# A change to a kernel

A Trainium2 kernel in raw Bass. Each change is traced through the code before it is run; then its result is given, and at the end why.

## The inputs

From the reference program:

~~~python
D_MODEL = 1024
BATCH = 1
SEQ = 1024
DEPTH = 1
DEC_BATCH = 8
DEC_SEQ = 16
PAST_LEN = 128
CHUNK = 64
N_META = 16
QBLOCK = 128
H_A = 4
DK_A = 32
DV_A = 64
GATE_RANK = 16
GATE_TAU = 16.0
H_B = 4
DH_B = 64
CONV_W = 4
H_C = 8
HKV_C = 2
DH_C = 64
H_IDX = 4
D_IDX = 32
TOPK_KEYS = 256
N_EXPERTS = 16
N_GROUPS = 4
TOPK_GROUPS = 1
TOP_K = 2
D_EXPERT = 256
W_A = H_A * DV_A
W_B = H_B * DH_B
W_C = H_C * DH_C
D_MIX = W_A + W_B + W_C
LN_EPS = 1e-5
ALPHA = (2 * DEPTH) ** 0.25
BETA = (8 * DEPTH) ** -0.25
_SPLITS = (
    ('a_q', H_A * DK_A), ('a_k', H_A * DK_A), ('a_v', W_A), ('a_g', GATE_RANK), ('a_r', W_A),
    ('b_qk', 2 * W_B), ('b_v', W_B), ('b_i', H_B), ('b_f', H_B), ('b_o', W_B),
    ('c_q', W_C), ('c_k', HKV_C * DH_C), ('c_v', HKV_C * DH_C),
    ('c_qi', H_IDX * D_IDX), ('c_w', H_IDX), ('c_ki', D_IDX),
)
D_IN = sum(n for _, n in _SPLITS)
kernel_name = 'hybrid_gla_mlstm_dsa_moe_stream_step'
~~~

The reference program's inputs, by name, type and shape:

~~~text
x_prompt: float32 [1, 1024, 1024]
x_sample: float32 [8, 16, 1024]
cache_k: float32 [1, 8, 128, 2, 64]
cache_v: float32 [1, 8, 128, 2, 64]
cache_kidx: float32 [1, 8, 128, 32]
state_gla: float32 [1, 8, 4, 32, 64]
state_mlstm_c: float32 [1, 8, 4, 64, 64]
state_mlstm_n: float32 [1, 8, 4, 64]
state_mlstm_m: float32 [1, 8, 4]
state_conv: float32 [1, 8, 3, 512]
meta_tokens: float32 [16, 1024]
ln_in_g: float32 [1024]
ln_in_b: float32 [1024]
w_in: float32 [1, 1024, 2748]
b_in: float32 [1, 2748]
w_gla_gate: float32 [1, 16, 128]
b_gla_gate: float32 [1, 128]
g_gla_norm: float32 [1, 256]
conv_w: float32 [1, 4, 512]
conv_b: float32 [1, 512]
b_forget: float32 [1, 4]
g_mlstm_norm: float32 [1, 256]
w_out: float32 [1, 1024, 1024]
ln1_g: float32 [1, 1024]
ln1_b: float32 [1, 1024]
w_router: float32 [1024, 16]
b_router: float32 [16]
w_gate: float32 [1, 16, 1024, 256]
w_up: float32 [1, 16, 1024, 256]
w_down: float32 [1, 16, 256, 1024]
ln2_g: float32 [1, 1024]
ln2_b: float32 [1, 1024]
~~~

## The kernel

This version passes the check below. Parts that the changes do not touch are left out, as marked.

~~~python
from contextlib import ExitStack
import concourse.bass as bass
import numpy as np
from concourse import mybir
F32 = mybir.dt.float32
I32 = mybir.dt.int32
U32 = mybir.dt.uint32
BF16 = mybir.dt.bfloat16
ALU = mybir.AluOpType
ACT = mybir.ActivationFunctionType
AX = mybir.AxisListType
ds = bass.ds
P = 128
D = 1024
KD = D // P
SEQ, NSEQ, SLEN, META = 1024, 8, 16, 16
NT = SEQ // P
# ... lines 18 to 21 left out
ALL = TOK + META
PROMPT = META + SEQ
PAST = 128
# ... lines 25 to 28 left out
TOPK_P, TOPK_S = 256, (PAST + SLEN) // 4
# ... lines 30 to 35 left out
TINY = float(np.finfo(np.float32).tiny)
# ... lines 37 to 39 left out
F_QI, F_KI, F_AQ, F_AK, F_BQ, F_BK, F_CQ, F_CK = 0, 1, 2, 3, 4, 6, 8, 12
FM = 13
UNIT = 64
# ... lines 43 to 58 left out
    def link(self, ins):
        self.k += 1
        ins.then_inc(self.sem, 1)
        self.eng.wait_ge(self.sem, self.base + self.k)
# ... lines 63 to 90 left out
def phase_norm_in(nc, m, d):
    with ExitStack() as ctx:
# ... lines 93 to 105 left out
        last = slice(2 * TG, 3 * TG)
# ... lines 107 to 204 left out
            def _(pe):
                def turn(t):
                    rows = rows_of(t)
                    pe.wait_ge(normal_ready, t + 1)
                    for b in range(2):
                        if t >= 2:
                            pe.wait_ge((low_copied, high_copied)[b], t - 1)
                        for k in range(4):
                            mm = nc.tensor.transpose(pT[2 * (t % 2) + b][:, k, 0:rows], x[0:rows, t, (4 * b + k) * P:(4 * b + k + 1) * P],
                                                     cols(m, "ident")[0:rows, 0:rows])
                        mm.then_inc(turned, 1)
                def tokens(t):
                    if t == 0:
                        pe.wait_ge(wtm_last_in, 32)
                    pe.wait_ge(low_copied, t + 1)
                    pe.wait_ge(high_copied, t + 1)
                    if t >= 4:
                        pe.wait_ge(tm_done, t - 3)
                    for k in range(KD):
                        mm = nc.tensor.matmul(pK[t % 4][:, 0:TG], m.hT[:, k, place(t):place(t) + P], m.wtm[:, k, last],
                                              start=k == 0, stop=k == KD - 1)
                    mm.then_inc(tm_ready, 1)
                pe.wait_ge(consts_in, 16)
                turn(0)
                for t in range(1, TT + 1):
                    turn(t)
                    tokens(t - 1)
SK = 2 * P
NK = [META + P * (t + 1) for t in range(NT)] + [SK]
KEY_AT = [sum(NK[:t]) for t in range(TT + 1)]
LATE = (NT - 2, NT - 1)
EXTRA = 4
SCORE_AT = [sum(NK[s] for s in range(t) if (s in LATE) == (t in LATE)) for t in range(TT)] + [
    sum(NK[t] for t in range(TT) if t not in LATE) + EXTRA]
def spans_of(n):
    parts = -(-n // 512)
    width = -(-n // parts // 16) * 16
    return [(a, min(a + width, n)) for a in range(0, n, width)]
def key_spans(t):
    return spans_of(NK[t]) if t < NT else [(0, SK)]
def q_cols(t):
    return slice(META + P * t, META + P * t + P)
def score_of(m, score, t, a, b):
    buf = m.late_score if t in LATE else score
    return buf[:, SCORE_AT[t] + a:SCORE_AT[t] + b]
def key_bias(nc, own, m, t, taken):
    N, at = NK[t], KEY_AT[t]
    if taken is None:
        own.link(nc.vector.memset(m.bias[:, at:at + N], 0.0))
    else:
        own.link(nc.vector.tensor_scalar(m.bias[:, at:at + N], taken, TAKEN, NEG, ALU.not_equal, ALU.mult))
    if t < NT:
        own.link(nc.vector.memset(m.bias[0:64, at + N - 64:at + N], NEG))
    else:
        own.link(nc.vector.tensor_tensor(m.bias[:, at + P:at + N], m.bias[:, at + P:at + N], cols(m, "otherseq"), ALU.add))
def rows_to(sp, m, d, name, landed):
    c, width = {"k": (CK, 128), "v": (CV, 128), "kidx": (CI, DI)}[name]
    out = d["p_" + name]
    sp.dma_start(out[0:META, :], m.tm[0:META, MT, c:c + width]).then_inc(landed, 16)
    sp.dma_start(out[META:PROMPT, :].rearrange("(j p) c -> p j c", p=P), m.tm[:, 0:NT, c:c + width]).then_inc(landed, 16)
    sp.dma_start(d["s_" + name], m.tm[:, SAMPLE, c:c + width]).then_inc(landed, 16)
def phase_project(nc, m, d):
    with ExitStack() as ctx:
        sem = Semaphores(nc, "p2_")
        sem.made += [m.wtm_in, m.normal_out]
        m.bias = m.at("key_bias", [P, KEY_AT[TT]], m.END - TT * 1024 - BIAS_BYTES, BF16)
        al = Bump(m, "p2_", m.SCR, m.END - TT * 1024 - BIAS_BYTES)
        al.o += 2 * KD * P * 4
        w, score = m.wfm, al("score", [P, SCORE_AT[TT]])
        hist, up, wc = al("hist", [P, 4, NSEQ, 3]), al("up", [P, NSEQ, SLEN + 3]), al("wc", [P, 4, 5])
        last_p, last_s = al("last_p", [P, 4, 3]), al("last_s", [P, 4, NSEQ, 3])
        both = Bump(m, "p2_", al.o, al.o + 8192)
        relu = al("relu", [P, 4, 512])
        acc, part = both("acc", [P, ALL]), both("part", [P, PROMPT // 2 + P])
        al = Bump(m, "p2_", m.END - TT * 1024, m.END)
        m.late_score = al("late_score", [P, sum(NK[t] for t in LATE)])
        late_spare = al("late_spare", [P, NK[1]])
        bfm, top, one = cols(m, "bfm"), al("top", [P, 8]), al("one", [P, 1])
        chosen = [t for t in range(NT) if NK[t] > TOPK_P]
        cnt, need = al("cnt", [P, len(chosen)]), al("need", [P, len(chosen)])
# ... lines 285 to 290 stand in the diff
        ps = [ctx.enter_context(nc.psum_tensor(f"p2_{i}", [P, 512], F32)) for i in range(6)]
        w_in = [sem("w_in0"), sem("w_in1")]
        (ki_copied, kiC_in, fm_ready, fm_copied, tm_ready, tm_copied, bias_added, zeroed, qiz_ready,
         raw_ready, relu_ready, relu_used, dve_own, round_own, conv_in, pool_own, acc_ready, silu_ready, keys_scaled, conv_out, rows_ready, rows_copied,
         trial_ready, signs_ready) = (sem(n) for n in (
            "ki_copied kiC_in fm_ready fm_copied tm_ready tm_copied bias_added zeroed qiz_ready "
            "raw_ready relu_ready relu_used dve_own round_own conv_in pool_own acc_ready silu_ready keys_scaled conv_out rows_ready rows_copied "
            "trial_ready signs_ready").split())
        spans = [(0, 512), (512, 1024), (1024, ALL)]
        i_rows = lambda h: slice(DI * h, DI * h + DI)
        QUARTER = ALL // HI
        quarter = lambda j: slice(QUARTER * j, QUARTER * j + QUARTER)
        n_relu = HI * sum(len(key_spans(t)) for t in range(TT))
        others = [(t, g) for t in range(TT) for g in range(2)]
        order = []
        for t in range(TT):
            fill = 1 if t in (3, 5, 6, 7) else 0
            order += [("scores", t, 0)] + [("tokens", *x) for x in others[:fill]]
            others = others[fill:]
        order += [("tokens", MT, 0)] + [("tokens", *x) for x in others]
        groups = [(t, g) for kind, t, g in order if kind == "tokens"]
        uses = [("features", i) for i in range(6)]
        for kind, t, g in order:
            for i in range(HI * len(key_spans(t)) if kind == "scores" else 1):
                uses.append((kind, sum(1 for x in uses if x[0] == kind)))
        bank = {x: ps[i % 6] for i, x in enumerate(uses)}
        rows_of = lambda t: META if t == MT else P
        ctx.enter_context(sem)
        with nc.Block() as block:
            @block.sync
            def _(sp):
                sp.dma_start(kiC[:, :, :], d["kiT_cache"]).then_inc(kiC_in, 16)
                sp.wait_ge(m.normal_out, 16 * TT)
                sp.dma_start(hist[:, :, :, :], d["conv_hist"]).then_inc(conv_in, 16)
                sp.dma_start(wc[:, :, :], d["conv_wb"]).then_inc(conv_in, 16)
                with sp.Fori(1, FM // 2) as r:
                    for u in range(2):
                        sp.wait_ge(fm_ready, 6 * r + (3 * u - 3))
                        sp.dma_start(w[:, u, :, :], d["w_fm"][2 * r + u, :, :, :]).then_inc(w_in[u], 16)
                sp.wait_ge(fm_ready, 3 * FM - 6)
                sp.dma_start(w[:, 0, :, :], d["w_fm"][FM - 1, :, :, :]).then_inc(w_in[0], 16)
                sp.wait_ge(bias_added, len(groups))
                rows_to(sp, m, d, "v", m.rows_out)
                sp.wait_ge(acc_ready, 4)
                sp.dma_start(d["p_conv"].rearrange("c p j -> p c j"), last_p[:, :, :]).then_inc(conv_out, 16)
                sp.dma_start(d["s_conv"].rearrange("c p i j -> p c i j"), last_s[:, :, :, :]).then_inc(conv_out, 16)
                sp.wait_ge(conv_out, 32)
            @block.gpsimd
            def _(pool):
                nc.gpsimd.memset(qiz[:, :, :], 0.0).then_inc(zeroed, 1)
                pool.wait_ge(zeroed, 1)
                pool.wait_ge(fm_copied, 3)
                nc.gpsimd.tensor_copy(bass.AP(qiz, 0, [[NSEQ * P, P], [P + SLEN, NSEQ], [1, SLEN]]),
                                      m.fm[:, F_QI, PROMPT:ALL].rearrange("p (i t) -> p i t", t=SLEN)).then_inc(qiz_ready, 1)
                for n, (t, g) in enumerate(groups):
                    rows, c = rows_of(t), slice(g * TG, (g + 1) * TG) if t < MT else slice(0, TP)
                    pool.wait_ge(tm_copied, n + 1)
                    nc.gpsimd.tensor_tensor(m.tm[0:rows, t, c], m.tm[0:rows, t, c], m.btm[0:rows, c], ALU.add).then_inc(bias_added, 1)
                pool.wait_ge(conv_in, 32)
                pool.wait_ge(relu_used, n_relu)
                own = Chain(pool, pool_own)
                g = nc.gpsimd
                for c in range(4):
                    pool.wait_ge(fm_copied, 3 * (F_BQ + c) + 3)
                    if c:
                        pool.wait_ge(silu_ready, c)
                    u = m.fm[:, F_BQ + c, :]
                    us = u[:, PROMPT:ALL].rearrange("p (i t) -> p i t", i=NSEQ)
                    accs = acc[:, PROMPT:ALL].rearrange("p (i t) -> p i t", i=NSEQ)
                    tap = lambda j: wc[:, c, j:j + 1]
                    g.tensor_copy(last_p[:, c, :], u[:, PROMPT - 3:PROMPT])
                    g.tensor_copy(last_s[:, c, :, :], us[:, :, SLEN - 3:SLEN])
                    g.tensor_copy(up[:, :, 0:3], hist[:, c, :, :])
                    own.link(g.tensor_copy(up[:, :, 3:SLEN + 3], us))
                    g.tensor_scalar(acc[:, 0:PROMPT], u[:, 0:PROMPT], tap(3), tap(4), ALU.mult, ALU.add)
                    own.link(g.tensor_scalar(accs, up[:, :, 3:SLEN + 3], tap(3), tap(4), ALU.mult, ALU.add))
                    half = PROMPT // 2
                    parts = part[:, half:half + P].rearrange("p (i t) -> p i t", i=NSEQ)
                    for j in range(1, 4):
                        for x, y in ((j, half), (half, PROMPT)):
# ... lines 371 to 378 left out
            def _(pe):
                def tile(r, u, free):
                    if r:
                        pe.wait_ge(w_in[u], 16 * r)
                    for c, (a, b) in enumerate(spans):
# ... lines 384 to 446 left out
                for t in range(TT + 1):
                    if t >= 6:
                        pe.wait_ge(rows_copied, t - 5)
                    rows, stream = (P, q_cols(t)) if t < MT else (META, slice(0, META))
# ... lines 451 to 454 left out
            def _(act):
# ... lines 456 to 493 left out
                            n_raw += 1
                copies = [("tokens", n) for n in range(n_tm, len(groups))] + [("features", n) for n in range(6, 3 * FM)]
                done = 0
                def copy_to(last):
                    nonlocal done
                    while done < last:
                        kind, n = copies[done]
                        done += 1
                        if kind == "tokens":
                            token_copy(n)
                            continue
                        k, c = n // 3, n % 3
                        if c == 0 and k > F_BK and k % 2:
                            silu((k - F_BK - 1) // 2)
                        feature_copy(k, c)
                def silu(c):
                    act.wait_ge(acc_ready, c + 1)
                    nc.scalar.activation(m.fm[:, F_BQ + c, :], acc[:, :], ACT.Silu).then_inc(silu_ready, 1)
                for b in range(32):
                    act.wait_ge(trial_ready, b + 1)
                    for n, (i, t) in enumerate(by_act):
                        nc.scalar.activation(m.bias[:, KEY_AT[t]:KEY_AT[t] + NK[t]], score_of(m, score, t, 0, NK[t]), ACT.Sign, scale=-1.0,
                                             bias=trial[:, i:i + 1].bitcast(F32), accum_out=signs[:, n:n + 1]).then_inc(signs_ready, 1)
                    copy_to(3 * (b + 1) // 4)
                copy_to(len(groups) + 4)
                act.wait_ge(bias_added, len(groups))
                nc.scalar.activation(m.tm[:, 0:TT, AR:AR + 256], m.tm[:, 0:TT, AR:AR + 256], ACT.Silu)
                nc.scalar.activation(m.tm[:, 0:TT, BO:BO + 256], m.tm[:, 0:TT, BO:BO + 256], ACT.Sigmoid)
                copy_to(len(copies))
                silu(3)
                for t in range(TT + 1):
                    act.wait_ge(rows_ready, t + 1)
                    nc.scalar.copy(m.tm[0:rows_of(t), t, CK:CK + P + DI], ps[t % 6][0:rows_of(t), 0:P + DI]).then_inc(rows_copied, 1)
            @block.vector
            def _(dve):
                own = Chain(dve, dve_own)
                n_raw = 0
                def scores(t):
                    nonlocal n_raw
                    for a, b in key_spans(t):
                        for h in range(HI):
                            n_raw += 1
                            dve.wait_ge(relu_ready, n_raw)
                            r, out = relu[:, (n_raw - 1) % 4, 0:b - a], score_of(m, score, t, a, b)
                            if h == 0:
                                ins = nc.vector.tensor_scalar(out, r, m.tm[:, t, CW + h:CW + h + 1], None, ALU.mult)
                            else:
                                ins = nc.vector.scalar_tensor_tensor(out, r, m.tm[:, t, CW + h:CW + h + 1], out, ALU.mult, ALU.add)
                            ins.then_inc(relu_used, 1)
                            dve.wait_ge(relu_used, n_raw)
                    if t < NT:
                        own.link(nc.vector.memset(score_of(m, score, t, NK[t] - 64, NK[t])[0:64], NEG))
                    else:
                        own.link(nc.vector.memset(score[:, SCORE_AT[NT] + SK:SCORE_AT[TT]], 3e38))
                        new = score_of(m, score, NT, P, SK)
                        own.link(nc.vector.tensor_tensor(new, new, cols(m, "otherseq"), ALU.add))
                def count(limit, i, t, op=ALU.is_ge):
                    at = KEY_AT[t]
                    return nc.vector.tensor_scalar(m.bias[:, at:at + NK[t]], score_of(m, score, t, 0, NK[t]), limit, 0.0, op, ALU.add,
                                                   accum_out=cnt[:, i:i + 1])
                def enough(b, scale):
                    ins = nc.vector.tensor_scalar(step[:, 0:len(by_dve)], cnt[:, 0:len(by_dve)], float(TOPK_P), scale, ALU.is_ge, ALU.mult)
                    dve.wait_ge(signs_ready, len(by_act) * (b + 1))
                    for n, (i, t) in enumerate(by_act):
                        ins = nc.vector.tensor_scalar(step[:, i:i + 1], signs[:, n:n + 1], float(NK[t] - 2 * TOPK_P), scale, ALU.is_le, ALU.mult)
                    own.link(ins)
                def bit_search():
                    nc.vector.memset(trial[:, :], 0).then_inc(trial_ready, 1)
                    for i, t in by_dve:
                        ins = count(0.0, i, t)
                    own.link(ins)
                    enough(0, 1.0)
                    own.link(nc.vector.tensor_scalar(best[:, :], step[:, :], 1.0, None, ALU.subtract))
                    for b in range(31):
                        bit = cols(m, "bits")[:, b:b + 1].bitcast(I32)
                        nc.vector.tensor_tensor(trial[:, :], best[:, :], over(bit, [P, len(chosen)]), ALU.bitwise_xor).then_inc(trial_ready, 1)
                        dve.wait_ge(trial_ready, b + 2)
                        for i, t in by_dve:
                            ins = count(trial[:, i:i + 1].bitcast(F32), i, t)
                        own.link(ins)
# ... lines 574 to 581 stand in the diff
                        x, tmp = score_of(m, score, t, 0, NK[t]), place_of(t)
# ... lines 583 to 600 stand in the diff
                        own.link(nc.vector.tensor_tensor_scan(tmp, over(one[:, 0:1], [P, N]), tie, 0.0, ALU.mult, ALU.add))
                        own.link(nc.vector.scalar_tensor_tensor(tmp, tmp, need[:, i:i + 1], tie, ALU.is_le, ALU.mult))
                        own.link(nc.vector.scalar_tensor_tensor(tmp, x, limit(i), tmp, ALU.is_gt, ALU.add))
                        own.link(nc.vector.tensor_scalar(tie, tmp, 0.0, NEG, ALU.is_equal, ALU.mult))
                        own.link(nc.vector.memset(m.bias[0:64, at + N - 64:at + N], NEG))
                def sample_keys():
                    src = score_of(m, score, NT, 0, SK + EXTRA)
                    for k in range((TOPK_S + EXTRA) // 8):
                        own.link(nc.vector.max(top[:, :], src))
                        own.link(nc.vector.match_replace(src, top[:, :], src, TAKEN))
                    key_bias(nc, own, m, NT, src[:, 0:SK])
                dve.wait_ge(fm_ready, 6)
                for j in range(2, HI):
                    for i in range(HI):
                        ins = nc.vector.tensor_scalar(m.fm[i_rows(i), F_KI, quarter(j)], ps[3][i_rows(j), 0:QUARTER],
                                                      bfm[i_rows(i), F_KI:F_KI + 1], None, ALU.add)
                ins.then_inc(ki_copied, 1)
                for t in range(TT):
                    scores(t)
                own.link(nc.vector.memset(one[:, :], 1.0))
# ... lines 621 to 628 stand in the diff
def phase_recurrent(nc, m, d):
    with ExitStack() as ctx:
        sem = Semaphores(nc, "p4_")
        sem.made += [m.rows_out]
        VE = DVA + 1
        NS, S_AT = 17, 16
        al = Bump(m, "p4_", m.HTO, m.CO)
        cum, z, soft, keep = (al(n, [P, ALL]) for n in ("cum", "z", "soft", "keep"))
        W, attm = al("W", [P, 2, 2, 2, P]), al("attm", [P, 2, HA, P])
        ex, opd = al("ex", [P, 2, 4, P]), al("opd", [P, 2, 4, P])
        S, C = al("S", [P, 256]), al("C", [P, 2, VE])
        gvz = Bump(m, "p4_", m.HTO + 2 * ALL * 4, m.HTO + 4 * ALL * 4)("gvz", [P, NSEQ, 256])
        al = Bump(m, "p4_", m.FMO, m.FMO + F_AQ * ALL * 4)
        S0, C0 = al("S0", [P, NSEQ, DVA]), al("C0", [P, 2, NSEQ, VE])
        kdT, kw, nlast = al("kdT", [P, 2, P]), al("kw", [P, 2, 256]), al("nlast", [P, 2, NSEQ])
        m.C0, m.nlast, m.states_out = C0, nlast, nc.alloc_semaphore("p6_states_out")
        al = Bump(m, "p4_", m.SCR, m.END - TT * 1024 - BIAS_BYTES)
        qbd = m.at("p4_qbd", [P, 2, HA, P], al.o)
        agT, gqz, mqz, mvz = al("agT", [RANK, ALL]), al("gqz", [P, NSEQ, P]), al("mqz", [P, 2, NSEQ, P]), al("mvz", [P, NSEQ, HB * VE])
        wg, bg, bf = al("wg", [RANK, P]), al("bg", [P, 1]), al("bf", [P, HB])
        tot, den, ones = al("tot", [P, 2, 2, VE]), al("den", [P, 2, 2]), al("ones", [P, P])
        fx, lf, gate, M = (al(n, [P, NS, HB]) for n in ("fx", "lf", "gate", "M"))
        arg, ms = al("arg", [P, 4, NS, HB]), al("ms", [P, 2, HB])
        xr, drop, local = al("xr", [P, P]), al("drop", [P, P]), al("local", [P, 2 * P])
        em, Me, drop2 = al("em", [P, HB, 9]), al("Me", [P, HB, 9]), al("drop2", [P, HB, 9])
        m0r, m0t = al("m0r", [P, NSEQ]), al("m0t", [P, HB])
        slb = al("slb", [P, 2, 16])
        mids, exm, kdm, rel_s, last_s = al("mids", [P, 3, NT + 1]), al("exm", [P, META]), al("kdm", [P, META]), al("rel_s", [P, P]), al("last_s", [P, P])
        kdTm, kwm = al("kdTm", [META, P]), al("kwm", [META, 256])
        MID, NEGM, CUM, LAST = range(4)
        QM, KE, KD_, QC = range(4)
        bk = ctx.enter_context(nc.psum_tensor("p4_b", [P, 8, 512], F32))
        gA, gO = (lambda h: bk[:, 0, P * h:P * h + P]), (lambda h: bk[:, 1, DVA * h:DVA * h + DVA])
        gK, gS, gS_AT = bk[:, 2, 0:P], bk[:, 2, P:P + 256], P
        mA = lambda e, p: bk[:, 3 + e, P * p:P * p + P]
        mI = lambda e, p: bk[:, 3 + e, 256 + VE * p:256 + VE * p + VE]
        pM = bk[:, 5, :].rearrange("p (h t) -> p h t", h=HB)
        mN, mC = (lambda e, p: bk[:, 6, VE * (2 * e + p):VE * (2 * e + p) + VE]), bk[:, 6, 260:260 + 2 * VE]
        mK = bk[:, 7, 0:256]
        p_cum, p_turn, p_back, p_dec = bk[:, 7, 256:324], bk[0:68, 7, 0:P], bk[:, 7, P:P + 108], bk[:, 7, 324:356]
        (par_in, f_in, m0_in, s0_in, c0_in, out, dve_own, act_own, pool_own, a_turned, aT_copied, z_ready, keep_ready, zeroed, mqz_ready,
         mvz_ready, gvz_ready, drop_ready, s_zeroed, pe_own) = (sem(n) for n in (
            "par_in f_in m0_in s0_in c0_in out dve_own act_own pool_own a_turned aT_copied z_ready keep_ready zeroed mqz_ready "
            "mvz_ready gvz_ready drop_ready s_zeroed pe_own").split())
        fx_ready, sp_ready, soft_ready, lf_ready, cum_ready, gate_ready, gate_turned, local_ready, back_ready, arg_ready, gates_ready, dec_ready, slb_ready, slb_exp = (
            sem(n) for n in "fx_ready sp_ready soft_ready lf_ready cum_ready gate_ready gate_turned local_ready back_ready arg_ready gates_ready dec_ready slb_ready slb_exp".split())
        scanned, exps_ready, kd_ready, qbd_ready, oper_ready, att_ready, attm_ready, kdT_ready, kdT_copied, g_inter, o_ready, o_copied, g_upd, g_state, g_done = (
            sem(n) for n in "scanned exps_ready kd_ready qbd_ready oper_ready att_ready attm_ready kdT_ready kdT_copied g_inter o_ready o_copied g_upd g_state g_done".split())
        max_ready, diff_ready, qk_ready, kT_ready, w_ready, kw_ready, pm_ready, m_inter, num_ready, m_upd, m_state, m_done, tot_ready, n_copied = (
            sem(n) for n in "max_ready diff_ready qk_ready kT_ready w_ready kw_ready pm_ready m_inter num_ready m_upd m_state m_done tot_ready n_copied".split())
        spans = [(0, 512), (512, 1024), (1024, ALL)]
        prompt = lambda ap: ap[:, META:PROMPT].rearrange("p (j t) -> p j t", t=P)
        sample = lambda ap: ap[:, PROMPT:ALL].rearrange("p (i t) -> p i t", t=SLEN)
        AQ, AK = m.fm[:, F_AQ, :], m.fm[:, F_AK, :]
        slot = lambda t: t + 1 if t < NT else S_AT
        g_rows = lambda h: slice(DKA * h, DKA * h + DKA)
        m_rows = lambda e: slice(64 * e, 64 * e + 64)
        bq, bk_ = (lambda e, p, c: m.fm[m_rows(e), F_BQ + p, c]), (lambda e, p, c: m.fm[m_rows(e), F_BK + p, c])
        v_a = lambda t, h, rows=P: m.tm[0:rows, t, AV + DVA * h:AV + DVA * h + DVA]
        v_b = lambda t, e, p, rows=P: m.tm[0:rows, t, BV + VE * (2 * p + e):BV + VE * (2 * p + e) + VE]
        by_parity = lambda ap: ap.rearrange("a (p e) -> a e p", e=2)
        every_two = [(p, e) for p in range(2) for e in range(2)]
        ctx.enter_context(sem)
        with nc.Block() as block:
            @block.sync
            def _(sp):
                sp.dma_start(bf[:, :], d["b_forget"].partition_broadcast(P)).then_inc(f_in, 16)
                sp.dma_start(wg[:, :], d["w_gla_gate"]).then_inc(par_in, 16)
                sp.dma_start(bg[:, :], d["b_gla_gate"]).then_inc(par_in, 16)
                sp.dma_start(m0r[64:64 + HB, :], d["m0"]).then_inc(m0_in, 16)
                sp.dma_start(m0t[:, :], d["m0_tokens"]).then_inc(m0_in, 16)
                sp.dma_start(S0[:, :, :], d["gla_state"]).then_inc(s0_in, 16)
                sp.dma_start(C0[:, :, :, :], d["mlstm_state"]).then_inc(c0_in, 16)
                rows_to(sp, m, d, "k", m.rows_out)
                rows_to(sp, m, d, "kidx", m.rows_out)
                n = 0
                def put(dst, src):
                    nonlocal n
                    n += 1
                    sp.dma_start(dst, src).then_inc(out, 16)
# ... lines 709 to 945 left out
            def _(act):
# ... lines 947 to 959 left out
                for c, (a, b) in enumerate(spans):
# ... lines 961 to 1021 left out
            def _(pe):
# ... lines 1023 to 1025 left out
                for j in range(3):
                    for i, t in enumerate(range(4 * j, min(4 * j + 4, TT))):
# ... lines 1028 to 1033 left out
                for c, (a, b) in enumerate(spans):
# ... lines 1035 to 1100 left out
                def cell_keys(t):
                    rows, src = (P, q_cols(t)) if t >= 0 else (META, slice(0, META))
# ... lines 1103 to 1173 left out
def phase_dsa(nc, m, d):
    with ExitStack() as ctx:
# ... lines 1176 to 1200 left out
        kv_rows = lambda h: slice(64 * (h // GQ), 64 * (h // GQ) + 64)
# ... lines 1202 to 1205 left out
        tiles = list(dict.fromkeys(t for t, j in pairs))
# ... lines 1207 to 1211 left out
        slab = {x: n for n, x in enumerate(slabs)}
        masked_at = {x: n + 1 for n, x in enumerate((p, s, i) for p in range(NP) for s, i in consumed(p))}
# ... lines 1214 to 1219 left out
        with nc.Block() as block:
# ... lines 1221 to 1235 left out
            def _(pool):
# ... lines 1237 to 1246 left out
                for n, t in enumerate(tiles):
# ... lines 1248 to 1269 left out
            def _(dve):
# ... lines 1271 to 1276 left out
                def output(p):
                    t, j = pairs[p]
                    dve.wait_ge(o_ready, p + 1)
                    dve.wait_ge(centred, tiles.index(t) + 1)
# ... lines 1281 to 1368 left out
            def _(pe):
                def logit_products(p):
# ... lines 1371 to 1374 left out
                    for s, (a, b) in enumerate(key_spans(t)):
# ... lines 1376 to 1390 left out
                def turn(g):
# ... lines 1392 to 1394 left out
                    for k in range(n_groups(t)):
# ... lines 1396 to 1401 left out
                        for j, (a, _) in enumerate(part):
                            mm = nc.tensor.transpose(pP[n % 2][0:rows, j, :], logit[:, g % 4, a:a + rows], cols(m, "ident"))
                        mm.then_inc(turned, 1)
                def values(p):
# ... lines 1406 to 1416 left out
                    if t == NT:
# ... lines 1418 to 1420 left out
                        for c in range(NSEQ):
                            own = slice(SLEN * c, SLEN * c + SLEN)
# ... lines 1423 to 1425 left out
                    else:
                        for j, (a, n) in enumerate(bl):
# ... lines 1428 to 1440 left out
def phase_out_route(nc, m, d):
    with ExitStack() as ctx:
        sem = Semaphores(nc, "p7_")
        late = Bump(m, "p7_", m.FMO, m.FMO + F_AQ * ALL * 4)("w_late", [P, KD - 6, D])
        w = lambda k: (m.w_out0[:, k, :] if k < 2 else m.w_out2[:, k - 2, :] if k < 6 else late[:, k - 6, :])
# ... lines 1446 to 1452 left out
        part = lambda k: slice(AR * (k // 2) + P * (k % 2), AR * (k // 2) + P * (k % 2) + P)
# ... lines 1454 to 1461 left out
        s, sb, both, pos, before = (T16(n) for n in ("s", "sb", "both", "pos", "before"))
# ... lines 1463 to 1492 left out
        with nc.Block() as block:
            @block.sync
            def _(sp):
                sp.dma_start(gb0[:, :, :], d["ln_in_gb"].partition_broadcast(P)).then_inc(gb0_in, 16)
                sp.dma_start(h0[:, 0, :], m.h0_dram[0:P, :]).then_inc(h0_in[0], 16)
                sp.dma_start(late[:, :, :], d["w_out"][:, 6:KD, :]).then_inc(late_in, 16)
# ... lines 1499 to 1554 left out
            def _(dve):
# ... lines 1556 to 1558 left out
                def moments(t):
                    u = t % 3
                    dve.wait_ge(h0_ready, t + 1)
                    for b in range(2):
                        half = slice(512 * b, 512 * b + 512)
# ... lines 1564 to 1632 left out
                L(V.tensor_scalar(bound[:, :], cols(m, "slotid")[:, 0:SLOTS], float(P), None, ALU.mult))
                L(V.tensor_scalar(row1[:, :], cols(m, "rowid"), 1.0, None, ALU.add))
                for j in range(2):
                    L(V.tensor_scalar(pads[:, :].rearrange("p (s j) -> p s j", j=2)[:, :, j], over(cols(m, "rowid")[:, j:j + 1], [P, SLOTS // 2]),
                                      float(TOK + 1), None, ALU.add))
# ... lines 1638 to 1659 left out
                L(V.scalar_tensor_tensor(pos[:, :, :], over(start[:, :].unsqueeze(1), [P, TT, NE]), float(UNIT), pos[:, :, :],
# ... lines 1661 to 1664 left out
                L(V.tensor_tensor(past128[:, :, :, :], over(slotf[:, :, :].unsqueeze(3), by_slot),
                                  over(bound[:, :].unsqueeze(1).unsqueeze(1), by_slot), ALU.is_ge))
# ... lines 1667 to 1670 left out
                L(V.tensor_scalar(tile_of[:, :, :], tile_of[:, :, :], -float(P), float(P), ALU.mult, ALU.add))
# ... lines 1672 to 1678 left out
                L(V.tensor_scalar(eidf[:, :], eidf[:, :], float(NE - 1), None, ALU.min))
                half = lambda ap, j: ap[:, :].rearrange("p (s j) -> p s j", j=COLS)[:, :, j]
                L(V.tensor_copy(m.high_e[:, :], half(eidf, 1)))
                for c in range(RING, NE, RING):
                    L(V.tensor_scalar(past[:, :], eidf[:, :], float(c), -float(RING), ALU.is_ge, ALU.mult))
# ... lines 1684 to 1686 left out
                L(V.tensor_scalar(rows_to[:, :], cum[:, :], float(UNIT), None, ALU.mult))
# ... lines 1688 to 1691 left out
                L(V.tensor_scalar(past[:, 0:SLOTS // 2], cols(m, "slotid")[:, 0:SLOTS // 2], 2.0, rows_to[:, NE - 1:NE], ALU.mult, ALU.is_lt))
# ... lines 1693 to 1696 left out
                L(V.scalar_tensor_tensor(spare[:, :], p2[:, 0:SLOTS], 0.5, pads[:, :], ALU.is_lt, ALU.mult))
# ... lines 1698 to 1741 left out
            def _(pe):
                def turn(t):
                    if t:
                        pe.wait_ge(yT_copied, t)
                    for i, k in enumerate(MAJOR):
# ... lines 1747 to 1811 left out
def phase_moe(nc, m, d):
    with ExitStack() as ctx:
# ... lines 1814 to 1838 left out
        low, high = slice(0, UNIT), slice(UNIT, P)
        ctx.enter_context(sem)
        with nc.Block() as block:
# ... lines 1842 to 2028 left out
            def _(pe):
# ... lines 2030 to 2037 left out
                def up(r, u, later):
# ... lines 2039 to 2044 left out
                    for k in range(KD):
                        nc.tensor.matmul(pG[u][low, :], xT[:, u, k, low], wgu[:, ds(slot, 1), k, :].rearrange("p a n -> p (a n)"),
# ... lines 2047 to 2057 left out
                def down(r, u, first=False):
# ... lines 2059 to 2064 left out
                    for b in range(2):
                        part = slice(512 * b, 512 * b + 512)
                        for k in range(2):
                            nc.tensor.matmul(pY[low, b, :], heT[:, u, k, low], wd[:, ds(slot, 1), k, part].rearrange("p a n -> p (a n)"),
# ... lines 2069 to 2137 left out
def lay_out(q):
# ... lines 2139 to 2162 left out
    o["consts"][:, slice(*CONSTS["bfm"])] = bf.reshape(FM, P).T
# ... lines 2164 to 2215 left out
~~~

## The check

Each version is built for the chip and then run in the instruction-level simulator with its race detector on. The run must end, and the outputs must be finite and agree with the reference within bounds. A version can fail by a data race, a semaphore race, a deadlock, NaN or inf, wrong values, a read of memory that it has not written, or a refusal by the build. The simulator fills memory that was never written with NaN and refuses most reads of bytes that still belong to an earlier tile.

## Change 1, to the kernel above

~~~diff
--- before.py
+++ after.py
@@ -285,6 +285,7 @@
         best, trial, step = (al(n, [P, len(chosen)], I32) for n in ("best", "trial", "step"))
         by_act = [(i, t) for i, t in enumerate(chosen) if t in LATE]
         by_dve = [(i, t) for i, t in enumerate(chosen) if t not in LATE]
+        own_cols = lambda tiles: slice(tiles[0][0], tiles[-1][0] + 1)
         signs, low = al("signs", [P, len(by_act)]), al("low", [P, len(chosen)])
         al = Bump(m, "p2_", m.own_o, m.HTO)
         qiz, kiC = al("qiz", [P, NSEQ, P]), al("kiC", [P, NSEQ, P])
@@ -574,8 +575,8 @@
                         enough(b + 1, float(1 << (30 - b)))
                         own.link(nc.vector.tensor_tensor(best[:, :], best[:, :], step[:, :], ALU.bitwise_xor))
                 def settle():
-                    a, z = by_act[0][0], by_act[-1][0] + 1
-                    v, size = best[:, a:z].bitcast(F32), low[:, a:z]
+                    late = own_cols(by_act)
+                    v, size = best[:, late].bitcast(F32), low[:, late]
                     own.link(nc.vector.scalar_tensor_tensor(size, v, -1.0, v, ALU.mult, ALU.max))
                     own.link(nc.vector.scalar_tensor_tensor(v, size, TINY, v, ALU.is_ge, ALU.mult))
                     for i, t in by_act:
@@ -583,18 +584,18 @@
                         count(best[:, i:i + 1].bitcast(F32), i, t, ALU.is_gt)
                         own.link(nc.vector.tensor_scalar(tmp, x, best[:, i:i + 1].bitcast(F32), 3e38, ALU.is_le, ALU.mult))
                         own.link(nc.vector.tensor_tensor_reduce(tmp, tmp, x, 1.0, 3e38, ALU.add, ALU.min, low[:, i:i + 1]))
-                    own.link(nc.vector.scalar_tensor_tensor(size, cnt[:, a:z], float(TOPK_P), size, ALU.is_ge, ALU.mult))
-                    own.link(nc.vector.scalar_tensor_tensor(v, cnt[:, a:z], float(TOPK_P), v, ALU.is_lt, ALU.mult))
+                    own.link(nc.vector.scalar_tensor_tensor(size, cnt[:, late], float(TOPK_P), size, ALU.is_ge, ALU.mult))
+                    own.link(nc.vector.scalar_tensor_tensor(v, cnt[:, late], float(TOPK_P), v, ALU.is_lt, ALU.mult))
                     own.link(nc.vector.tensor_tensor(v, v, size, ALU.add))
                 def place_of(t):
                     return late_spare[:, 0:NK[t]] if t == 1 else score[:, 0:NK[t]]
-                def first_ties():
+                def first_ties(tiles):
                     limit = lambda i: best[:, i:i + 1].bitcast(F32)
-                    for i, t in enumerate(chosen):
+                    for i, t in tiles:
                         ins = count(limit(i), i, t, ALU.is_gt)
                     own.link(ins)
-                    own.link(nc.vector.tensor_scalar(need[:, :], cnt[:, :], -1.0, float(TOPK_P), ALU.mult, ALU.add))
-                    for i, t in enumerate(chosen):
+                    own.link(nc.vector.tensor_scalar(need[:, own_cols(tiles)], cnt[:, own_cols(tiles)], -1.0, float(TOPK_P), ALU.mult, ALU.add))
+                    for i, t in tiles:
                         at, N = KEY_AT[t], NK[t]
                         tie, x, tmp = m.bias[:, at:at + N], score_of(m, score, t, 0, N), place_of(t)
                         own.link(nc.vector.tensor_scalar(tie, x, limit(i), None, ALU.is_equal))
@@ -621,8 +622,9 @@
                 key_bias(nc, own, m, 0, None)
                 bit_search()
                 sample_keys()
+                first_ties(by_dve)
                 settle()
-                first_ties()
+                first_ties(by_act)
                 for c in range(2):
                     dve.wait_ge(silu_ready, 3 + c)
                     nc.vector.tensor_scalar(m.fm[:, F_BK + c, :], m.fm[:, F_BK + c, :], DHB ** -0.5, None, ALU.mult).then_inc(keys_scaled, 1)
~~~

### Trace

1. The hunks, in the diff's order.
 - Hunk 1 adds the Python lambda `own_cols(tiles)`, which makes a column slice from the first and last `i`. It allocates no memory.
 - Hunk 2, in `settle`, replaces `a:z` by `late = own_cols(by_act)` for `best` and `low`.
 - Hunk 3 does the same for `cnt` in `settle`. It gives `first_ties` a parameter `tiles`, so its count loop, the `need` instruction and the tie loop cover only those tiles. It touches `cnt`, `need`, `best`, `low`, `one`, `m.bias`, `score`, `m.late_score`, `late_spare` and `dve_own`.
 - Hunk 4 replaces `settle(); first_ties()` by `first_ties(by_dve)`, `settle()`, `first_ties(by_act)`.

2. Tile numbers. `NK[t] = 16 + 128(t+1)` gives 144, 272, 400, 528, 656, 784, 912, 1040 for t = 0..7, and `NK[8]` is 256. `chosen` holds the t < 8 with NK > 256, so t = 1..7 with i = 0..6. `LATE` is (6, 7). Hence `by_dve` is (0,1), (1,2), (2,3), (3,4), (4,5) and `by_act` is (5,6), (6,7).

3. `own_cols`: are the columns of each list contiguous? `by_dve` gives `slice(0, 5)` and `by_act` gives `slice(5, 7)`. The old `a, z` were 5 and 7, so the operands in `settle` are the same bytes. `step[:, 0:len(by_dve)]` in `enough` already treats columns 0..4 as the by_dve columns. Together the two slices cover all 7 columns of `need` without overlap.

4. Names. `own_cols` is made in `phase_project` before the block and both closures see it. `late` is local to `settle`. `place_of` is defined after `settle` but before any call. `tiles` is a local parameter. Nothing is unbound.

5. Layout of `score`. `SCORE_AT` for the tiles that are not late: t=0 at 0, t=1 at 144, t=2 at 416, t=3 at 816, t=4 at 1344, t=5 at 2000, t=8 at 2784 (to 3044 with `EXTRA`). Tiles 6 and 7 live in `m.late_score` at 0 and 912. Scratch is `place_of(t)`: `late_spare` for t = 1, else `score[:, 0:NK[t]]`.

6. Does the scratch in `first_ties(by_dve)` hit scores that are still to be read?
 - t=1: scratch in `late_spare`, 272 wide as allocated; x is 144..416.
 - t=2: scratch 0..400 overlaps tiles 0 and 1; x is 416..816. Tile 1 is finished, and tile 0 has its bias from `key_bias(..., 0, None)`, which reads no scores.
 - t=3: scratch 0..528 reaches into tile 2, finished; x is 816..1344.
 - t=4: scratch 0..656, x 1344..2000. t=5: scratch 0..784, x 2000..2784.
 All counts for t = 1..5 are issued before the first scratch write, and x of the current tile never overlaps its own scratch. The order t = 1, 2, 3, 4, 5 is safe.

7. Now `settle` in its new place. For t=6 it writes scratch `score[:, 0:912]`, for t=7 `score[:, 0:1040]`. These cover scores of tiles 1 and 2 and part of tile 3. Is any of them read afterwards? Of the tie work only `first_ties(by_act)` follows `settle`, and its x is in `m.late_score`. So nothing reads the clobbered columns. In the earlier order `settle` ran before the ties of tiles 1..3 and overwrote their scores with `3e38` sums, so the old ordering carried a hazard which the check evidently did not catch; the new order removes it. The sample scores at 2784 and up are outside both scratches and are consumed by `sample_keys()` earlier anyway.

8. Does `first_ties(by_dve)` need something from `settle`? It reads `best[:, i]`, i = 0..4. `bit_search` leaves these final with the linked xor at b = 30; `settle` alters only columns 5..6. It reads `cnt` 0..4, just rewritten by its own counts, and `need` 0..4, just written. It also reads `one`, set by a linked `memset` before these calls. No unwritten byte is read.

9. Does `settle` need something that `first_ties(by_dve)` now spoils? It reads `best` 5..6, `cnt` 5..6, `low` 5..6 and late scores. The by_dve pass writes `cnt` 0..4, `need` 0..4, bias of tiles 1..5, `late_spare` and `score` 0..784. None overlaps. The `low` values read by the last `size` operations come from `tensor_tensor_reduce(..., low[:, i:i + 1])`, as before. `late_spare` follows `late_score` as its own allocation, so it cannot hit tiles 6 or 7.

10. `first_ties(by_act)`: counts for t = 6 and 7 read `best` 5..6 after the linked `own.link(nc.vector.tensor_tensor(v, v, size, ALU.add))`. `need[:, 5:7]` comes from `cnt[:, 5:7]` after the linked last count. Scratch 0..912 and 0..1040 is rewritten by the scan before it is read.

11. Same-engine ordering. The Trainium skill warns that a Vector read-after-write needs a semaphore despite the DRAIN. Within the count loop `ins` is the last count and `own.link(ins)` increments and waits. Is one link enough for the four earlier counts? The Trainium skill states that the VectorE queue is strict FIFO, so the increment on the last count, which `own.link(ins)` waits for, covers the four earlier counts, the pattern `bit_search` uses with the same five tiles. For by_act there are two counts with the link on the second; the earlier one is covered by that wait. In `settle`, `cnt` from the unlinked `count` is read only after further linked instructions. Each phase begins after a linked last instruction, so scratch reuse from `first_ties(by_dve)` to `settle` is ordered.

12. Other engines. ACT writes bias of tiles 6 and 7 and `signs` in its 32 passes; `enough(31, ...)` waits for `signs_ready` at `2 * 32 = 64`, so all are done before either new call. ACT reads only late scores and `trial`. Pool writes `acc` and `part` in `both`, beyond `score`. No cross-engine access moves before its wait.

13. Semaphores. The split adds one count link and one `need` link, so `dve_own` climbs by 2 more. `link` computes `base + k` itself, so its waits follow. `keys_scaled` and the waits on `silu_ready` 3 and 4 come later as before; ACT does not wait on the ties to issue those Silus, its trials being all released in `bit_search`. No cycle arises.

14. Legality. The narrowed operands are `[P,5]` and `[P,2]` fp32 slices at 4-byte multiples in SBUF, on all 128 partitions, for an instruction already used with `[P,7]`. No space grows.

15. Weighing. The riskiest new access is the `settle` scratch `score[:, 0:1040]` directly after the by_dve ties, closed by `first_ties(by_dve)` standing before it and by its last linked `memset` on `m.bias`. No fault was found; the remaining doubt is in the parts left out. The forecast is that the check passes.

Verdict before the run: it passes the check (chance of passing: 95 in 100).

### Result

The version passed the check. It also gave the right result on a Trainium2 chip.

## Why change 1 passed

A near version read memory that it had not written, or went out of bounds:

~~~text
RuntimeError: Attempt to read data for sbuf tensor p2_cnt_636 (id: 31) accessed memory that's partially uninitialized
~~~

From that version to this one:

~~~diff
--- before.py
+++ after.py
@@ -286,4 +286,5 @@
         by_act = [(i, t) for i, t in enumerate(chosen) if t in LATE]
         by_dve = [(i, t) for i, t in enumerate(chosen) if t not in LATE]
+        own_cols = lambda tiles: slice(tiles[0][0], tiles[-1][0] + 1)
         signs, low = al("signs", [P, len(by_act)]), al("low", [P, len(chosen)])
         al = Bump(m, "p2_", m.own_o, m.HTO)
@@ -575,6 +576,6 @@
                         own.link(nc.vector.tensor_tensor(best[:, :], best[:, :], step[:, :], ALU.bitwise_xor))
                 def settle():
-                    a, z = by_act[0][0], by_act[-1][0] + 1
-                    v, size = best[:, a:z].bitcast(F32), low[:, a:z]
+                    late = own_cols(by_act)
+                    v, size = best[:, late].bitcast(F32), low[:, late]
                     own.link(nc.vector.scalar_tensor_tensor(size, v, -1.0, v, ALU.mult, ALU.max))
                     own.link(nc.vector.scalar_tensor_tensor(v, size, TINY, v, ALU.is_ge, ALU.mult))
@@ -584,6 +585,6 @@
                         own.link(nc.vector.tensor_scalar(tmp, x, best[:, i:i + 1].bitcast(F32), 3e38, ALU.is_le, ALU.mult))
                         own.link(nc.vector.tensor_tensor_reduce(tmp, tmp, x, 1.0, 3e38, ALU.add, ALU.min, low[:, i:i + 1]))
-                    own.link(nc.vector.scalar_tensor_tensor(size, cnt[:, a:z], float(TOPK_P), size, ALU.is_ge, ALU.mult))
-                    own.link(nc.vector.scalar_tensor_tensor(v, cnt[:, a:z], float(TOPK_P), v, ALU.is_lt, ALU.mult))
+                    own.link(nc.vector.scalar_tensor_tensor(size, cnt[:, late], float(TOPK_P), size, ALU.is_ge, ALU.mult))
+                    own.link(nc.vector.scalar_tensor_tensor(v, cnt[:, late], float(TOPK_P), v, ALU.is_lt, ALU.mult))
                     own.link(nc.vector.tensor_tensor(v, v, size, ALU.add))
                 def place_of(t):
@@ -594,5 +595,5 @@
                         ins = count(limit(i), i, t, ALU.is_gt)
                     own.link(ins)
-                    own.link(nc.vector.tensor_scalar(need[:, :], cnt[:, :], -1.0, float(TOPK_P), ALU.mult, ALU.add))
+                    own.link(nc.vector.tensor_scalar(need[:, own_cols(tiles)], cnt[:, own_cols(tiles)], -1.0, float(TOPK_P), ALU.mult, ALU.add))
                     for i, t in tiles:
                         at, N = KEY_AT[t], NK[t]
~~~

The place that could most easily have broken is the `need` instruction in `first_ties`. `bit_search` counts with `for i, t in by_dve`, so it writes only columns 0 to 4 of `cnt`. Columns 5 and 6, for tiles 6 and 7, get their first write from `count(...)` inside `settle`, since their search goes through `signs`. The change now runs `first_ties(by_dve)` before `settle()`.

The line `need[:, own_cols(tiles)], cnt[:, own_cols(tiles)]` keeps that call to `slice(0, 5)`, all just counted. `first_ties(by_act)` then uses `slice(5, 7)` after its own two counts.

The near version kept `need[:, :], cnt[:, :]`. Its message names `p2_cnt_636` as "partially uninitialized", which fits five of seven columns written. The message does not name the instruction, but of the differing lines only this one changes which columns are read; the `late` edits select the same columns 5 and 6 as `a:z`. The deciding rule, no read of unwritten memory, comes from the check and the message.

The kernel before the change also read `cnt[:, :]`; there `settle()` and the count loop over all of `chosen` came first. The order is sound too: the scratch of `settle`, `score[:, 0:1040]` at most, overwrites scores of tiles 0 to 3 only after the ties of tiles 1 to 5 are done.

The trace in hindsight. Step 8 decided it, with step 10: `cnt` 0..4 is "just rewritten by its own counts", and 5..6 is counted before the second `need`. Step 15 instead ranked the `settle` scratch as riskiest; the near run shows the `cnt` operand was the access that broke.

Step 12 is false in "ACT reads only late scores and `trial`". ACT's program also runs `copy_to`, which takes in `silu`, reading `acc`, and it applies Silu and Sigmoid to `m.tm`. None of those printed reads meets the moved tie work.

The recounted widths, offsets, 64 for `signs_ready` and two added links hold. The pass settles the doubt about left-out parts for this version. Step 7's clobbering under the old order follows from the code, though that kernel passed.

To carry over. When a helper over all tiles is split by tile list and one part is moved ahead of another routine, check every whole-buffer operand left in it against the columns written by that point, here `cnt[:, :]` with two columns first counted in `settle`.
